# A change to a kernel

A Trainium2 kernel in raw Bass. Each change is traced through the code before it is run; then its result is given, and at the end why.

## The inputs

From the reference program:

~~~python
D_MODEL = 1024
BATCH = 1
SEQ = 256
DEPTH = 2
HEAD_DIM = 64
N_MIX_HEADS = D_MODEL // HEAD_DIM
CONV_WIDTH = D_MODEL // 4
CONV_GROUPS = CONV_WIDTH // HEAD_DIM
RET_HEADS = (N_MIX_HEADS - CONV_GROUPS) // 2
MOBA_HEADS = N_MIX_HEADS - CONV_GROUPS - RET_HEADS
RET_WIDTH = RET_HEADS * HEAD_DIM
MOBA_WIDTH = MOBA_HEADS * HEAD_DIM
IN_COLS = 4 * RET_WIDTH + 3 * MOBA_WIDTH + 3 * CONV_WIDTH
CONV_K = 3
RET_CHUNK = 128
MOBA_BLOCK = 256
MOBA_TOPK = 3
MOBA_Q_CHUNK = 16
REL_BUCKETS = 32
REL_MAX_DIST = 128
ROPE_BASE = 10000.0
D_FF = 256 * ((8 * D_MODEL // 3 + 255) // 256)
DN_ALPHA = (2.0 * DEPTH) ** 0.25
DN_BETA = (8.0 * DEPTH) ** -0.25
LN_EPS = 1e-5
F32 = jnp.float32
CTX_LEN = 256
GRID_W = 64
N_Q_HEADS = 8
N_KV_HEADS = 2
GQA_GROUP = N_Q_HEADS // N_KV_HEADS
Q_WIDTH = N_Q_HEADS * HEAD_DIM
KV_WIDTH = N_KV_HEADS * HEAD_DIM
CONV_WIDTH_2 = D_MODEL - Q_WIDTH
CONV_KERNEL = 31
IN_COLS_2 = Q_WIDTH + 2 * KV_WIDTH + 2 * CONV_WIDTH_2
Q_BLOCK = 128
def setup_inputs(seed=0):
    out = dict(first_inputs(seed))
    for name, value in second_inputs(seed + 1).items():
        if name != "x":
            out[name + "_2"] = value
    return out
def setup_inputs(seed=0):
    import zlib
    import numpy as np
    out = dict(_drawn_inputs(seed))
    spreads = {}
    factors = {'rel_bias': 3.522,
     'q_gain_2': 8.0,
     'k_gain_2': 8.0,
     'conv_b_2': 3.861,
     'ln_g_2': 4.602,
     'ln_b_2': 5.14,
     'beta_attn_2': 5.265,
     'beta_conv_2': 5.383,
     'final_g_2': 2.825}
    for name, (base, spread) in spreads.items():
        noise = np.random.default_rng([zlib.crc32(name.encode()), seed]).standard_normal(out[name].shape)
        drawn = base * np.exp(spread * noise) if base else spread * noise
        out[name] = __import__('jax').numpy.asarray(drawn.astype(out[name].dtype))
    for name, factor in factors.items():
        out[name] = (out[name] * factor).astype(out[name].dtype)
    return out
~~~

## The kernel

This version passes the check below. Parts that the changes do not touch are left out, as marked.

~~~python
from collections import namedtuple
from contextlib import ExitStack
import concourse.bass as bass
import numpy as np
from concourse import mybir
F32 = mybir.dt.float32
I32 = mybir.dt.int32
U32 = mybir.dt.uint32
ALU = mybir.AluOpType
ACT = mybir.ActivationFunctionType
AX = mybir.AxisListType.X
P = 128
D = 1024
S = 256
TT = S // P
DK = D // P
L = 2
# ... lines 18 to 35 left out
PICKS = EH * TOPK
N_EXP = EK * EK
LOW = -3.0e38
RING = 8
BESIDE = RING + TT
# ... lines 41 to 57 left out
LEFT = 26
FOUND = [(0, 0, 1), (0, 1, 2)] + [(t, 2 * q, 2 * q + 2) for t in range(TT) for q in range(4) if t + q]
UPS = 3
WS = 4
WCOL = 4096
# ... lines 63 to 69 stand in the diff
C_COS1, C_SIN1 = C_IOTA + 16, C_IOTA + 16 + TT * 32
C_COS2, C_SIN2 = C_SIN1 + TT * 32, C_SIN1 + 2 * TT * 32
C_END = C_SIN2 + TT * 32
PER_LAYER = ("inputs_loaded rows_loaded late_rows_loaded stored groups_done dve_step silu_ready gates_loaded stat_ready "
# ... lines 74 to 81 left out
        self.n, self.at = 0, {}
    def mark(self, *name):
        self.n += 1
        self.at[name] = self.n
        return 1
    def of(self, *name):
        return self.at[name]
class Banks:
    def __init__(self, pe, banks):
        self.pe, self.banks, self.i, self.read_out = pe, banks, 0, {}
# ... lines 92 to 100 left out
        self.banks, self.i = [x for x in self.in_turn() if x != b], 0
    def put_back(self, b):
        self.banks, self.i = [b] + self.in_turn(), 0
# ... lines 104 to 121 left out
def program(nc, A, out):
    with ExitStack() as ctx:
# ... lines 124 to 131 left out
        row_landed = [sem(f"row_landed{i}") for i in range(BESIDE)]
        pair_landed = [sem(f"pair_landed{i}") for i in range(PLACES)]
        first_loaded = [sem(f"first_loaded{i}") for i in range(WS)]
        raw_loaded = sem("raw_loaded")
        small_loaded = sem("small_loaded")
        gains_loaded = sem("gains_loaded")
        x_loaded = sem("x_loaded")
        cleared = sem("cleared")
        consts_loaded = sem("consts_loaded")
        mod_read = sem("mod_read")
# ... lines 142 to 156 left out
        layers = [layer_signals(l) for l in range(L)]
        first_and_last = [(one.weights_loaded[0].num, one[-1].num) for one in layers]
        def clear_layer(pool, l):
            pool.sem_clear(range(first_and_last[l][0], first_and_last[l][1] + 1))
            pool.sem_inc(cleared, 1)
        mod_dram = nc.dram_tensor("mod_dram", (L, 2, 6 * D), F32, kind="Internal").ap()
# ... lines 163 to 165 left out
        cx_dram = nc.dram_tensor("cx_dram", (P, TT * D), F32, kind="Internal").ap()
# ... lines 167 to 173 left out
        X = sbuf("X", [P, TT, D])
        W = sbuf("W", [P, WS, WCOL])
        XT = sbuf("XT", [P, DK, S])
        CT = sbuf("CT", [P, DK, S])
        ROWS = sbuf("ROWS", [P, RING, D])
# ... lines 179 to 188 left out
        XF = X[:].rearrange("p t d -> p (t d)")
        MODB = XF[0:1, 0:D]
        MODS = XF[:, D:D + 2 * MODW].rearrange("p (i n) -> p i n", i=2)
# ... lines 192 to 194 left out
        KV = sbuf("KV", [P, 2 * D])
# ... lines 196 to 198 left out
        PS = ctx.enter_context(nc.psum_tensor("PS", [P, 8, 512], F32))
        x_dram = A["x"].rearrange("o (t p) d -> p (o t) d", p=P)
# ... lines 201 to 215 left out
        def transposes(pe, s, banks, groups, name, src, n_k, sem_, base, width=P):
# ... lines 217 to 236 left out
        def first_load(sp, c, layer):
            if layer < L:
                name, n = "w_in", 512
                sp.dma_start(wslot(c, DK, n), wview(name, layer, c * 512, n)).then_inc(first_loaded[c], 16)
            else:
                name, o, n = CHUNKS2[c]
                sp.dma_start(wslot(c, DK, n), wview(name, layer - L, o, n)).then_inc(first_loaded[c], 16)
        def mod_rows(engine, l, who):
            engine.dma_start(MODR, mod_dram[l][who:who + 1, 0:2 * D].rearrange("o (k p) -> (o k) p", p=P)).then_inc(small_loaded, 16)
# ... lines 246 to 256 left out
        def raw_load(sp, l):
            sp.dma_start(RAW[0:3 * FT, :], A["ffn_conv_w"].rearrange("l k (f p) -> l (k f) p", p=P)[l]).then_inc(raw_loaded, 16)
            sp.dma_start(RAW[3 * FT:3 * FT + 6, :], A["conv_w"].rearrange("l k (f p) -> l (k f) p", p=P)[l]).then_inc(raw_loaded, 16)
# ... lines 260 to 273 left out
        def beside_slot(l, n):
            i = (l * 2 * PICKS + n) % BESIDE
            return ROWS[:, i, :] if i < RING else ACC[:, i - RING, :]
        def beside_in(engine, l, n):
            n += l * 2 * PICKS
            engine.wait_ge(row_landed[n % BESIDE], 16 * (n // BESIDE + 1))
        def left_slot(i):
            return i if i < RING else 2 + (i - RING) % (RING - 2)
        def left_in(engine, i):
            slot = left_slot(i)
            beside = (L * 2 * PICKS - LEFT - 1 - slot) // BESIDE + 1
            engine.wait_ge(row_landed[slot], 16 * (beside + (1 if i < RING else 2 + (i - RING) // (RING - 2))))
# ... lines 286 to 290 left out
        def mod_half(g):
            s0 = {LOWER: 0, UPPER: 2}[MOD_HOME[g]]
            return W[:, s0:s0 + 2, :].rearrange("p s n -> p (s n)").rearrange("p (j k n) -> p j k n", j=MODP, k=DK)
        def mod_piece(g, j):
            if MOD_HOME[g] in PIECES:
                return PIECES[MOD_HOME[g]][j].rearrange("p (k n) -> p k n", k=DK)
            return mod_half(g)[:, j]
# ... lines 298 to 304 stand in the diff
            return A["w_mod_2"][l, i * n:(i + 1) * n].rearrange("(p j k n) -> p j k n", p=P, j=MODP, k=DK)
        def mod_load_piece(sp, g, j):
            sp.dma_start(mod_piece(g, j), mod_src(g)[:, j]).then_inc(mod_landed(g), 16)
        def mod_load(sp, g):
            if MOD_HOME[g] in PIECES:
                for j in range(MODP):
                    mod_load_piece(sp, g, j)
            else:
                sp.dma_start(mod_half(g), mod_src(g)).then_inc(mod_landed(g), 16)
        def mod_bias(sp, g):
            l, i = divmod(g, MODS_N)
            sp.dma_start(mod_bias_row(g), A["b_mod_2"][l:l + 1, i * D:(i + 1) * D]).then_inc(mod_bias_loaded, 16)
        def mod_pe(pe, s, banks, groups, g):
            pe.wait_ge(mod_landed(g), 16 * sum(MODP if MOD_HOME[i] in PIECES else 1 for i in range(g + 1) if mod_landed(i) is mod_landed(g)))
            pe.wait_ge(mod_bias_loaded, 16 * max(g + 1, MOD_SETUP))
            b = banks.take(mod_read, g + 1)
            for k in range(DK + 1):
                for j in range(MODP):
                    rows = slice(32 * j, 32 * j + 32)
                    if k < DK:
                        nc.tensor.matmul(PS[rows, b, 0:MODW], SC[:, k, :], mod_piece(g, j)[:, k, :], start=k == 0, stop=False,
                                         tile_position=(0, 32 * j))
                    else:
                        ins = nc.tensor.matmul(PS[rows, b, 0:MODW], ONE[:], mod_bias_row(g)[:, j * MODW:(j + 1) * MODW], start=False, stop=True,
                                               tile_position=(0, 32 * j))
            ins.then_inc(s.groups_done, groups.mark("mod", g))
            groups.at["mod", g, "bank"] = b
        def mod_act(act, s, groups, g):
# ... lines 333 to 343 stand in the diff
            if g:
                engine.wait_ge(mod_stored[1], 32 * ((g + 1) // 2))
        GAIN = G[:, 0:2 * HD].rearrange("p (i d) -> p i d", i=2)
        MODR = G[0:16, 2 * HD:2 * HD + P]
        COLR = G[0:TAPS2 + 3, 2 * HD + P:2 * HD + P + CW2]
        LNR = G[:, 2 * HD + P + CW2:2 * HD + P + 3 * CW2].rearrange("p (i n) -> p i n", i=2)
        def stream_buffers(ph, latent):
            B = {}
            B["KTC"] = KV[:, 0:L * KVH * S].rearrange("p (l h s) -> p l h s", l=L, h=KVH)
            B["VC"] = KV[:, L * KVH * S:KV_WORDS].rearrange("p (l t n) -> p l t n", l=L, t=TT)
            B["QR"] = sbuf("QR", [P, TT, QW + 2 * KVW], at=ph)
            B["T1"] = PROD[:, 0:TT * 320].rearrange("p (t n) -> p t n", t=TT)
            B["QKT"] = sbuf("QKT", [P, 2 * D], at=ph)
            B["QT"] = B["QKT"][:, 0:D].rearrange("p (k s) -> p k s", k=QH // 2)
            B["KT"] = B["QKT"][:, D:2 * D].rearrange("p (h s) -> p h s", h=KVH)
            B["V"] = sbuf("V", [P, 2 * TT, KVW], at=ph)
# ... lines 360 to 365 left out
            B["PROJ2"] = sbuf("PROJ2", [P, 2 * D if latent else TT * QKV2], at=ph)
            B["PROJ"] = B["PROJ2"][:, 0:TT * QKV2].rearrange("p (t n) -> p t n", t=TT)
            B["COLC"] = sbuf("COLC", [P, CW2 // P, TAPS2 + 3], at=ph)
            B["MODC"] = sbuf("MODC", [P, 16], at=ph)
            B["ROW"] = [ACC[:, 0, :], ACC[:, 1, :], sbuf("ROW", [P, D], at=ph)[:]]
            AR = ROWS[:].rearrange("p k d -> p (k d)")
            B["U"] = AR[:, 0:2048].rearrange("p (j s) -> p j s", j=8)
            B["PAD"] = AR[:, 2048:2048 + 4 * (S + 2 * HALO)].rearrange("p (j s) -> p j s", j=4)
            B["PR"] = AR[:, 4096:5120].rearrange("p (i n) -> p i n", i=2)
            B["PT"] = AR[:, 5120:6144].rearrange("p (i n) -> p i n", i=2)
            B["T2"] = AR[:, 4096:4736].rearrange("p (t n) -> p t n", t=TT)
            B["Y"] = AR[:, 6144:7168].rearrange("p (t n) -> p t n", t=TT)
            B["O"] = AR[:, 7168:8192].rearrange("p (t n) -> p t n", t=TT)
            B["SC"] = [AR[:, 0:2048], AR[:, 2048:4096]]
            B["QPT"] = AR[:, 6144:8192].rearrange("p (t h s) -> p t h s", t=TT, h=EH)
            B["CAND"] = B["HOT"] = B["QR"][:].rearrange("p t n -> p (t n)")[:, 1024:1280] if latent else AR[:, 4096:6144]
            B["KPT"] = B["QR"][:].rearrange("p t n -> p (t n)")[:, 0:1024].rearrange("p (h k) -> p h k", h=EH)
            B["KEYS"] = B["PROJ2"][:, 0:1024]
            if latent:
                B["EARLY"] = [AR[:, 2 * D:4 * D], G[:, 0:2 * D], B["PROJ2"][:, 0:2 * D], KV[:, 0:2 * D]]
# ... lines 386 to 392 left out
            return B
        HEADS = [[(0, 2), (2, 4), (4, 8)], [(0, 4), (4, 8)]]
        HEADS2 = [[(0, 1), (1, 2), (2, 4), (4, 6), (6, 8)], [(0, 2), (2, 4), (4, 6), (6, 8)]]
        def heads_up_to(heads, t, h):
# ... lines 397 to 403 stand in the diff
            for j in range(CW2 // P):
                nc.tensor.transpose(PS[:, b, j * 34:j * 34 + 34], COLR[:, j * P:(j + 1) * P], ident[0:34, 0:34])
            nc.tensor.transpose(PS[:, b, 136:152], MODR, ident[0:16, 0:16]).then_inc(s.groups_done, groups.mark("cols"))
            groups.at["cols", "bank"] = b
# ... lines 408 to 418 left out
        def stream_pe_in(pe, s, banks, groups, B, beside=None, first=0, turned=0):
            for i, (c, t) in enumerate(PROJ2_ORDER):
# ... lines 421 to 428 left out
                matmul_rows(pe, b, (0, n), lambda k: XT[:, k, t * P:(t + 1) * P],
                            lambda k: wslot(c, DK, n)[:, k, :], DK).then_inc(s.groups_done, groups.mark("proj", c, t))
                groups.at["proj", c, t, "bank"] = b
            for j in range(8):
# ... lines 433 to 436 left out
                matmul_rows(pe, b, (0, S), lambda k: wslot(c, DK, 512)[:, k, (j % 4) * P:(j % 4 + 1) * P],
                            lambda k: XT[:, k, :], DK).then_inc(s.groups_done, groups.mark("u", j))
                groups.at["u", j, "bank"] = b
            if beside:
                beside(banks, 0)
# ... lines 442 to 444 left out
        def context_mixer_pe(pe, s, banks, groups, B, beside):
# ... lines 446 to 449 left out
            for i in range(n + 3):
# ... lines 451 to 484 left out
                if i >= 3:
# ... lines 486 to 489 left out
                    for kb in range(nb):
                        ins = nc.tensor.matmul(PS[:, 6 + t, h * HD:(h + 1) * HD], B["PT"][:, j % 2, kb * P:(kb + 1) * P],
                                               B["V"][:, kb, kv * HD:(kv + 1) * HD], start=(kb == 0), stop=(kb == nb - 1))
# ... lines 493 to 497 left out
            for t in range(TT):
                for c in range(2):
# ... lines 500 to 502 left out
                    matmul_rows(pe, b, (0, 512), lambda k: CT[:, 4 + k, t * P:(t + 1) * P],
# ... lines 504 to 516 left out
            for t in range(TT):
                for c in range(2):
                    b = banks.take(s.mix_read, t * 2 + c + 1)
                    matmul_rows(pe, b, (0, 512), lambda k: CT[:, k, t * P:(t + 1) * P],
                                lambda k: wslot(c, DK, 512)[:, k, :], 4).then_inc(s.groups_done, groups.mark("mix", c, t))
                    groups.at["mix", c, t, "bank"] = b
            turn_h, queries, scores = peer_pe(pe, s, banks, groups, B, HEADS, 1)
            for t in range(TT):
                turn_h(t)
# ... lines 526 to 531 stand in the diff
                for j in range(2):
                    b = banks.take(s.xT_ready, 4 + t * 2 + j + 1)
                    for k in range(4):
                        o = (4 * j + k) * P
# ... lines 536 to 538 left out
            def queries(t, u, within=None):
# ... lines 540 to 544 left out
                for h in range(h0, h1):
# ... lines 546 to 548 left out
                    ins = matmul_rows(pe, b, ((h - h0) * P, (h - h0 + 1) * P), lambda k: wslot(2 + j, DK, 512)[:, k, i * P:(i + 1) * P],
                                      lambda k: XT[:, k, t * P:(t + 1) * P], DK)
# ... lines 551 to 704 left out
        def stream_sp(sp, s, groups, B, l, who, beside=None, first=0, left=False, before=None):
# ... lines 706 to 711 left out
            def gates():
                for i in range(3):
                    sp.dma_start(B["ROW"][i], m[:, (2 + i) * D:(3 + i) * D].to_broadcast([P, D])).then_inc(s.gates_loaded, 16)
            def late_chunk(c):
                name, o, n = CHUNKS2[c]
                sp.dma_start(wslot(c % WS, DK, n), wview(name, l, o, n)).then_inc(s.weights_loaded[c % WS], 16)
            if beside:
                beside(late_chunk, gates)
            else:
                before()
                gates()
                if left:
                    sp.wait_ge(left_used, LEFT)
                    sp.dma_start(cs_dram[L - 1], H[:, 0, :]).then_inc(s.stored, 16)
# ... lines 726 to 753 left out
        def stream_act_in(act, s, groups, B, nk, beside=None, left=False, turned=0, rooted=0):
            bank = bank_for(act, s, groups)
            for i, (c, t) in enumerate(PROJ2_ORDER):
# ... lines 757 to 760 left out
                nc.scalar.copy(B["PROJ"][:, t, o:o + n], PS[:, b, 0:n]).then_inc(s.proj_ready, 1)
# ... lines 762 to 779 left out
        def context_mixer_act(act, s, groups, B, beside):
            bank = bank_for(act, s, groups)
            n, nk = TT * QH, S
            def columns_in(name, k0, beta):
                for j in range(2):
                    b = bank(name, j)
                    for k in range(2 * j, 2 * j + 2):
                        ins = nc.scalar.activation(CT[:, k0 + k, :], PS[:, b, (k % 2) * S:(k % 2 + 1) * S], ACT.Copy,
                                                   scale=B["COLC"][:, k, beta:beta + 1])
                    ins.then_inc(s.catT_ready, 1)
            for i in range(n + 2):
                if i - 1 in MOD_STEPS:
                    beside(1 + MOD_STEPS.index(i - 1))
# ... lines 793 to 807 left out
                if i >= 2:
# ... lines 809 to 812 left out
                    nc.scalar.copy(B["PT"][:, j % 2, 0:nk], PS[:, b, 0:nk]).then_inc(s.probsT_ready, 1)
# ... lines 814 to 820 left out
            for g in range(2):
                b = bank("keys", g)
                nc.scalar.copy(B["KPT"][:, 4 * g:4 * g + 4, :].rearrange("p h k -> p (h k)"), PS[:, b, :]
# ... lines 824 to 828 left out
            for t in range(TT):
                h_turned(t)
                if t == 0:
                    root(act, s, 1, 7, 1.0 / D, 1)
# ... lines 833 to 838 stand in the diff
                for j in range(2):
                    b = bank("hT", t, j)
                    nc.scalar.copy(XT[:, 4 * j:4 * j + 4, t * P:(t + 1) * P], PS[:, b, :].rearrange("p (k s) -> p k s", k=4)
                                   ).then_inc(s.xT_ready, 1)
            def queries_in(t, u):
                h0, h1 = heads[t][u]
                b = bank("pq", t, u)
                nc.scalar.copy(B["QPT"][:, t, h0:h1, :].rearrange("p h s -> p (h s)"), PS[:, b, 0:(h1 - h0) * P]
                               ).then_inc(s.picksT_ready, 1)
            def scores_in(t, u):
                h0, h1 = heads[t][u]
                for c in range(2):
                    b = bank("ps", t, u, c)
                    dst = B["SC"][t].rearrange("p (h c k) -> p h c k", c=2, k=EK)[:, h0:h1, c, :]
                    nc.scalar.copy(dst, PS[:, b, 0:(h1 - h0) * P].rearrange("p (h k) -> p h k", h=h1 - h0)).then_inc(s.score_read, 1)
# ... lines 854 to 858 left out
        def latent_mixer_act(act, s, groups, B, left):
# ... lines 860 to 869 left out
            def probs_turned(j):
# ... lines 871 to 873 left out
                nc.scalar.copy(B["PT"][:, j % 2, 0:nk], PS[:, b, 0:nk]).then_inc(s.probsT_ready, 1)
# ... lines 875 to 877 left out
            def branch_turned(name, t):
                b = bank("catT", name, t)
                k0, beta = {"O": (0, TAPS2 + 1), "Y": (4, TAPS2 + 2)}[name]
                for k in range(4):
                    ins = nc.scalar.activation(CT[:, k0 + k, t * P:(t + 1) * P], PS[:, b, k * P:(k + 1) * P], ACT.Copy,
# ... lines 883 to 905 left out
            if left:
                act.wait_ge(s.stored, 16)
# ... lines 908 to 914 left out
            for c in range(2):
                b = bank("product", "Y", 1, c)
                nc.scalar.copy(H[:, 1, c * 512:(c + 1) * 512], PS[:, b, :]).then_inc(s.y_read, 1)
# ... lines 918 to 951 left out
        def copy_h(s, t):
            nc.scalar.copy(h_of(t), H[:, t, :]).then_inc(s.h_copied, 1)
# ... lines 954 to 960 left out
        def stream_pool(pool, s, groups, B, left=False):
            if left:
                for i in range(LEFT):
                    if i >= RING:
                        pool.wait_ge(left_used, i - RING + 3)
                    else:
                        last = L * 2 * PICKS - LEFT - 1
                        pool.wait_ge(beside_used, last - (last - left_slot(i)) % BESIDE + 1)
# ... lines 969 to 1012 left out
        def stream_dve_in(dve, s, link, norms, groups, B, SRC, l, latent, stage, left=False, turned=0):
# ... lines 1014 to 1067 left out
            link(nc.vector.tensor_copy(B["V"][:, v0:v0 + TT, :], B["PROJ"][:, :, QW + KVW:QKV2]))
# ... lines 1069 to 1071 left out
                link(nc.vector.tensor_copy(B["V"][:, 0:TT, :], B["VC"][:].rearrange("p l t n -> p l (t n)")[:, bass.ds(l, 1), :].rearrange("p o n -> p (o n)").rearrange("p (t n) -> p t n", t=TT)))
# ... lines 1073 to 1090 left out
        def context_mixer_dve(dve, s, link, norms, groups, B, SRC):
# ... lines 1092 to 1135 left out
            link(nc.vector.tensor_scalar(B["ROW"][2], B["ROW"][2], 1.0, None, ALU.add))
            for t in range(TT):
# ... lines 1138 to 1144 left out
                link(nc.vector.tensor_tensor(H[:, t, :], H[:, t, :], B["ROW"][0], ALU.mult))
# ... lines 1146 to 1148 left out
                link(nc.vector.scalar_tensor_tensor(H[:, t, :], SRC[:, t, :], r[:, 0:1], B["ROW"][2], ALU.mult, ALU.mult))
                nc.vector.tensor_tensor(H[:, t, :], H[:, t, :], B["ROW"][1], ALU.add).then_inc(s.h_ready, 1)
        def latent_mixer_dve(dve, s, link, norms, groups, B, SRC):
# ... lines 1152 to 1189 left out
                link(nc.vector.scalar_tensor_tensor(H[:, t, :], SRC[:, t, :], r[:, 0:1], B["ROW"][2], ALU.mult, ALU.mult))
            def shifted_h(t):
                nc.vector.tensor_tensor(H[:, t, :], H[:, t, :], B["ROW"][1], ALU.add).then_inc(s.h_ready, 1)
# ... lines 1193 to 1211 left out
            link(nc.vector.tensor_scalar(B["ROW"][2], B["ROW"][2], 1.0, None, ALU.add))
# ... lines 1213 to 1218 left out
            link(nc.vector.tensor_tensor(H[:, 0, :], H[:, 0, :], B["ROW"][0], ALU.mult))
# ... lines 1220 to 1236 left out
                link(nc.vector.scalar_tensor_tensor(H[:, 1, :], H[:, 1, :], ri[:, 0, 1:2], B["ROW"][0], ALU.mult, ALU.mult))
# ... lines 1238 to 1325 left out
            return search_keys, search_pairs, softmax_tail
        with ExitStack() as ph:
            BC = stream_buffers(ph, False)
            CX = sbuf("CX", [P, TT, D], at=ph)
# ... lines 1330 to 1338 stand in the diff
            REL = BC["TV"][:].rearrange("p g k -> p (g k)")[0:REL_BUCKETS + 1, 0:MOBA_H]
# ... lines 1340 to 1348 stand in the diff
                pe.wait_ge(s.silu_ready, 1)
                b = banks.take(s.cols_ready, 1)
                nc.tensor.transpose(PS[:, b, 0:16], SCS, ident[0:16, 0:16]).then_inc(s.groups_done, groups.mark("sc"))
                groups.at["sc", "bank"] = b
# ... lines 1353 to 1358 left out
                for g in range(MOD_SETUP):
                    mod_pe(pe, s, banks, groups, g)
            def bias_pe(pe, banks):
                s, groups = layers[0], of_setup
                pe.wait_ge(s.late_rows_loaded, 12 * 16)
                for h in range(MOBA_H):
                    b = banks.take(s.score_read, h + 1)
                    nc.tensor.matmul(PS[:, b, 0:NB], flip, HANK[h], start=True, stop=True).then_inc(s.groups_done, groups.mark("bias", h))
                    groups.at["bias", h, "bank"] = b
            def bias_sp(sp):
                for h in range(MOBA_H):
                    for first, n, o in ((P, P, 0), (0, 2 * P, P)):
                        src = bass.AP(rel_dram, h * (2 * S - 1) + first, [[1, P], [1, n]])
                        sp.dma_start(HANK[h][:, o:o + n], src).then_inc(layers[0].late_rows_loaded, 16)
            def bias_act(act):
                s, groups = layers[0], of_setup
                for h in range(MOBA_H):
                    act.wait_ge(s.groups_done, groups.of("bias", h))
                    nc.scalar.copy(HANK[h], PS[:, groups.at["bias", h, "bank"], 0:NB]).then_inc(s.score_read, 1)
                act.wait_ge(s.score_read, MOBA_H)
                act.dma_start(bias_dram[:, 0:5 * NB], AR[:, 6 * D:6 * D + 5 * NB]).then_inc(s.stored, 16)
                act.dma_start(bias_dram[:, 5 * NB:6 * NB], HANK[5]).then_inc(s.stored, 16)
            def setup_sp(sp):
# ... lines 1382 to 1385 left out
                for g in range(MOD_SETUP):
                    mod_bias(sp, g)
                sp.dma_start(CX[:], ctx_dram).then_inc(ctx_loaded, 16)
                for g in range(MOD_SETUP):
                    mod_load(sp, g)
                small_rows(sp, 0)
                for c in range(WS):
                    first_load(sp, c, L)
                sp.wait_ge(s.groups_done, of_setup.of("mod", MOD_SETUP - 1))
                mod_bias(sp, MOD_SETUP)
                mod_load(sp, MOD_SETUP)
            def setup_act(act):
# ... lines 1398 to 1403 left out
                nc.scalar.copy(RELT, PS[0:MOBA_H, groups.at["rel", "bank"], 0:2 * S - 1]).then_inc(s.proj_ready, 1)
                act.wait_ge(s.proj_ready, 1)
                act.dma_start(rel_dram.ap(), RELT).then_inc(s.stored, 16)
# ... lines 1407 to 1421 left out
            def context_pe_cols(pe, banks):
                s, groups = layers[1], of_context
# ... lines 1424 to 1430 left out
                for g in range(MOD_SETUP):
                    pe.wait_ge(mod_read, g + 1)
                    for half in range(2):
                        o = (2 * g + half) * P
                        ins = nc.tensor.transpose(PS[:, b, o:o + P], MODS[:, g, half * P:(half + 1) * P], ident)
                ins.then_inc(s.groups_done, groups.mark("modT"))
                groups.at["modT", "bank"] = b
            def context_dve_cols(dve):
                s, groups = layers[1], of_context
                dve.wait_ge(s.groups_done, groups.of("modT"))
                for g in range(MOD_SETUP):
                    src = PS[:, groups.at["modT", "bank"], 2 * g * P:2 * (g + 1) * P].rearrange("p (h j w) -> p h j w", h=2, j=MODP)[:, :, :, 1]
                    dst = BC["MODC"][:, 8 * g:8 * g + 8].rearrange("p (j h) -> p h j", h=2)
                    nc.vector.tensor_scalar(dst, src, float(g), None, ALU.add)
                nc.vector.tensor_copy(BC["COLC"][:].rearrange("p j n -> p (j n)"), PS[:, groups.at["cols", "bank"], 0:136]).then_inc(s.cols_ready, 1)
            def context_pe(pe):
                s, groups = layers[1], of_context
                banks = Banks(pe, [0, 1, 2, 3, 4, 5])
                setup_pe(pe, banks)
                for t in range(TT):
                    stream_pe_turn(pe, s, banks, groups, BC, t)
                context_pe_cols(pe, banks)
                def beside(banks, i):
                    mod_pe(pe, s, banks, groups, MOD_SETUP + i)
                stream_pe_in(pe, s, banks, groups, BC, beside, first=1, turned=TT)
                context_mixer_pe(pe, s, banks, groups, BC, beside)
                for g in range(MOD_BESIDE, L * MODS_N):
                    mod_pe(pe, s, banks, groups, g)
                    if g == BIAS_BEHIND:
                        bias_pe(pe, banks)
            def context_sp(sp):
                s, groups = layers[1], of_context
                setup_sp(sp)
                def beside(late_chunk, gates):
                    sp.wait_ge(s.groups_done, groups.of("proj", 1, 1))
                    mod_load(sp, 4)
                    sp.wait_ge(s.groups_done, groups.of("u", 7))
                    mod_load(sp, 3)
                    sp.wait_ge(s.groups_done, groups.of("mod", 2))
# ... lines 1470 to 1517 stand in the diff
                    mod_act(act, s, groups, MOD_SETUP + i)
                setup_act(act)
                stream_act_in(act, s, groups, BC, S, beside, rooted=TT)
                act.wait_ge(consts_loaded, 16)
                context_mixer_act(act, s, groups, BC, beside)
                for g in range(MOD_BESIDE, L * MODS_N):
                    mod_act(act, s, groups, g)
                    if g == BIAS_BEHIND:
# ... lines 1526 to 1531 stand in the diff
                dve.wait_ge(consts_loaded, 16)
                dve.wait_ge(ctx_loaded, 16)
                link = dve_chain(dve, s)
                norms = norm_steps(dve, s, link)
                for t in range(TT):
                    stream_dve_stat(dve, norms, CX, t)
                    dve.wait_ge(s.stat_ready, t + 1)
                for t in range(TT):
                    stream_dve_norm(dve, s, norms, BC, CX, t)
                context_dve_cols(dve)
                dve.wait_ge(layers[0].stored, 16)
                stream_dve_in(dve, s, link, norms, groups, BC, CX, 0, False, 0, turned=TT)
                context_mixer_dve(dve, s, link, norms, groups, BC, CX)
                search_keys, search_pairs, softmax_tail = search_for(dve, s, link, BC, HEADS, False, 1)
# ... lines 1546 to 1551 left out
            def context_pool(pool):
                s, groups = layers[1], of_context
                pool.wait_ge(consts_loaded, 16)
                stream_pool(pool, s, groups, BC)
        with ExitStack() as ph:
# ... lines 1557 to 1567 left out
            QROT = CT[:].rearrange("p k s -> p (k s)")[:, 0:TT * 2 * RW].rearrange("p (t n) -> p t n", t=TT)
            SQ = CT[:].rearrange("p k s -> p (k s)")[:, 0:TT * RW].rearrange("p (t n) -> p t n", t=TT)
            RT = XT
# ... lines 1571 to 1602 left out
            def first_pe(pe):
                for l in range(L):
                    s, groups = layers[l], of_first[l]
                    banks = Banks(pe, [0, 1, 2, 3])
                    if l == 0:
# ... lines 1608 to 1610 left out
                        pe.wait_ge(x_loaded, 16)
                    else:
                        pe.wait_ge(cleared, 2)
                    pe.wait_ge(raw_loaded, 16 * 2 * (l + 1))
# ... lines 1615 to 1639 left out
                    for j in range(6):
# ... lines 1641 to 1645 left out
                        matmul_rows(pe, b, (0, S), lambda k: wslot(c % WS, DK, n)[:, k, (j % 4) * P:(j % 4 + 1) * P],
                                    lambda k: XT[:, k, :], DK).then_inc(s.groups_done, groups.mark("u", j))
# ... lines 1648 to 1757 left out
            def first_sp(sp):
                for l in range(L):
# ... lines 1760 to 1764 left out
                    else:
                        sp.wait_ge(cleared, 2)
                        sp.wait_ge(layers[0].stored, 16)
# ... lines 1768 to 1818 left out
                    if l == 0:
                        sp.wait_ge(beside_used, 2 * PICKS)
                        sp.dma_start(cs_dram[l], PROD[:]).then_inc(s.stored, 16)
            def first_act(act):
# ... lines 1823 to 1830 left out
                def h_in_psum(l):
                    if l:
                        act.wait_ge(layers[l - 1].down_read, 2 * TT)
                    nc.scalar.copy(PS[:, 6:8, :].rearrange("p n d -> p (n d)"), H[:, l, :]).then_inc(layers[l].h_copied, 1)
                for l in range(L):
# ... lines 1836 to 1841 left out
                    for i, (c, t) in enumerate(PROJ_ORDER):
# ... lines 1843 to 1846 left out
                        nc.scalar.copy(PROJ[:, t, o:o + n], PS[:, b, 0:n]).then_inc(s.proj_ready, 1)
                        if l and i == 0:
                            h_in_psum(l)
                    for j in range(6):
                        b = bank(l, "u", j)
                        nc.scalar.copy(CONV[:, j, :], PS[:, b, 0:S]).then_inc(s.conv_in_ready, 1)
# ... lines 1853 to 1855 left out
                    for j in range(3):
                        b = bank(l, "mqk", j)
                        nc.scalar.copy(MT(2 * j), PS[:, b, 0:S])
                        nc.scalar.copy(MT(2 * j + 1), PS[:, b, S:2 * S]).then_inc(s.qkT_ready, 1)
                    for j in range(3):
                        b = bank(l, "rqk", j)
                        nc.scalar.copy(RT[:, 2 * j:2 * j + 2, :].rearrange("p k s -> p (k s)"), PS[:, b, :]).then_inc(s.qkT_ready, 1)
# ... lines 1863 to 1869 left out
                    for name, k0 in (("yT", 0), ("oT", 3)):
                        for j in range(2):
                            b = bank(l, name, j)
                            n = 2 - j
                            nc.scalar.copy(CT[:, k0 + 2 * j:k0 + 2 * j + n, :].rearrange("p k s -> p (k s)"), PS[:, b, 0:n * S]).then_inc(s.catT_ready, 1)
# ... lines 1875 to 1881 left out
                    def hidden(i, r):
                        act.wait_ge(s.groups_done, of_first[l].of("up", i, 0))
                        act.wait_ge(s.conv_done, max(i, 1))
                        nc.scalar.copy(APAD[:, r, :, 2:2 + S], PS[:, 2 * r, :].rearrange("p (j s) -> p j s", j=2)).then_inc(s.up_read, 1)
# ... lines 1886 to 1899 left out
            def first_dve(dve):
# ... lines 1901 to 1903 left out
                for l in range(L):
# ... lines 1905 to 1954 left out
                    nc.vector.tensor_tensor(CT[:, 6:8, :], CT[:, 6:8, :], CONV[:, 0:2, :], ALU.mult).then_inc(s.conv_ready, 1)
# ... lines 1956 to 2008 left out
                    def norm(t, halves, i, rows):
# ... lines 2010 to 2021 left out
                        nc.vector.tensor_tensor(X[:, t, :], X[:, t, :], PROJ[:, 1, rows:rows + D], ALU.add).then_inc(s.h_ready, 1)
                    dve.wait_ge(s.late_rows_loaded, 32)
                    for t in range(TT):
# ... lines 2025 to 2030 left out
                        norm(t, lambda n: X[:, t, n * 512:(n + 1) * 512], 1 + t, 0)
# ... lines 2032 to 2074 left out
                            columns(l + 1)
                        if l + 1 == L:
                            latent_dve_head(dve, t)
            def first_pool(pool):
# ... lines 2079 to 2093 stand in the diff
                                pool.wait_ge(layers[0].stored, 16)
                            clear_layer(pool, 1 - l)
                        if l * 2 * PICKS + n >= BESIDE:
                            pool.wait_ge(beside_used, l * 2 * PICKS + n - BESIDE + 1)
# ... lines 2098 to 2100 left out
                        ).then_inc(row_landed[(l * 2 * PICKS + n) % BESIDE], 16)
        AR = ROWS[:].rearrange("p k d -> p (k d)")
        KX = AR[:, 0:2 * D].rearrange("p (t d) -> p t d", t=TT)
        KS = AR[:, 2 * D:4 * D].rearrange("p (t d) -> p t d", t=TT)
        KGATE = AR[:, 4 * D:5 * D]
        KVS = AR[:, 5 * D:5 * D + TT * 2 * KVW].rearrange("p (t n) -> p t n", t=TT)
        KD = AR[:, 6 * D:6 * D + TT * 2 * KVW].rearrange("p (t h c d) -> p t h c d", t=TT, h=KVH, c=2)
        KW = CT
# ... lines 2109 to 2116 left out
        def keys_pe_proj(pe, s, banks, groups):
            pe.wait_ge(s.xT_ready, 12)
            for t in range(TT):
                b = banks.take(s.proj_ready, 4 + t + 1)
                matmul_rows(pe, b, (0, 2 * KVW), lambda k: XT[:, k, t * P:(t + 1) * P], lambda k: KW[:, k, :], DK).then_inc(
# ... lines 2122 to 2126 left out
        def keys_sp(sp, s, B):
            sp.wait_ge(s.picks_ready, TT * EH)
            sp.wait_ge(s.stored, 16)
            for dst, src in ((KX, cx_dram.rearrange("p (t d) -> p t d", t=TT)), (KS, cs_dram.rearrange("t p d -> p t d")),
                             (KGATE, mod_dram[0, 1:2, 5 * D:6 * D].to_broadcast([P, D])),
                             (GAIN[:, 1, :], A["k_gain_2"][1:2, :].to_broadcast([P, HD])),
                             (MODR, mod_dram[1, 1:2, 0:2 * D].rearrange("o (k p) -> (o k) p", p=P)),
# ... lines 2134 to 2143 left out
        def keys_act_proj(act, s, groups):
            for t in range(TT):
                act.wait_ge(s.groups_done, groups.of("kproj", t))
                nc.scalar.copy(KVS[:, t, :], PS[:, groups.at["kproj", t, "bank"], 0:2 * KVW]).then_inc(s.proj_ready, 1)
        def keys_act_turn(act, s, groups, B):
            act.wait_ge(s.groups_done, groups.of("kT", 0))
            nc.scalar.copy(B["KTC"][:, 1], PS[:, groups.at["kT", 0, "bank"], :].rearrange("p (k s) -> p k s", k=KVH)).then_inc(s.qkT_ready, 1)
# ... lines 2151 to 2191 left out
        with ExitStack() as ph:
# ... lines 2193 to 2244 left out
            def latent_sp(sp):
                for l in range(L):
# ... lines 2247 to 2255 left out
                    sp.dma_start(B["ROW"][2], mod_dram[l][0:1, 5 * D:6 * D].to_broadcast([P, D])).then_inc(s.rows_loaded, 16)
# ... lines 2257 to 2266 left out
                for t in range(TT):
                    sp.wait_ge(final_ready, t + 1)
                    sp.dma_start(out_dram[:, t, :], X[:, t, :]).then_inc(out_stored, 16)
# ... lines 2270 to 2324 left out
            def latent_dve(dve):
                def final(t):
# ... lines 2327 to 2329 left out
                    nc.vector.scalar_tensor_tensor(X[:, t, :], X[:, t, :], r[:, 0:1], FG[:], ALU.mult, ALU.mult).then_inc(final_ready, 1)
                for l in range(L):
# ... lines 2332 to 2339 left out
                    def onto_stream(t):
# ... lines 2341 to 2343 left out
                        link(nc.vector.tensor_tensor(ACC[:, t, :], sums, B["ROW"][2], ALU.mult))
                        nc.vector.tensor_tensor(X[:, t, :], X[:, t, :], ACC[:, t, :], ALU.add).then_inc(s.sums_added, 1)
# ... lines 2346 to 2471 left out
def chunked(given):
    w = {n: by_chunk(given[n], [512] * (given[n].shape[-1] // 512)) for n in ("w_out", "w_o_2", "peer_wq_2")}
    mod = given["w_mod_2"].reshape(L, DK, P, MODS_N, MODP, MODW)
# ... lines 2475 to 2503 left out
~~~

## The check

Each version is built for the chip and then run in the instruction-level simulator with its race detector on. The run must end, and the outputs must be finite and agree with the reference within bounds. A version can fail by a data race, a semaphore race, a deadlock, NaN or inf, wrong values, a read of memory that it has not written, or a refusal by the build. The simulator fills memory that was never written with NaN and refuses most reads of bytes that still belong to an earlier tile.

## Change 1, to the kernel above

~~~diff
--- before.py
+++ after.py
@@ -63,7 +63,7 @@
 MODS_N, MODP, MODW = 6, 4, D // 4
 MOD_SETUP, MOD_BESIDE = 2, 6
 FRONT, SECOND, LOWER, UPPER, TAIL = range(5)
-MOD_HOME = [FRONT, SECOND, SECOND, UPPER, LOWER, UPPER, LOWER, TAIL, UPPER, LOWER, TAIL, UPPER]
+MOD_HOME = [FRONT, SECOND, SECOND, UPPER, LOWER, LOWER, TAIL, LOWER, UPPER, TAIL, LOWER, UPPER]
 PAIRED_ROWS = [(0, 4, TOPK), (4, TOPK, 4)]
 PAIRED = sum((a1 - a0) * nb for a0, a1, nb in PAIRED_ROWS)
 C_ID, C_FLIP, C_IOTA = 0, P, 2 * P
@@ -298,7 +298,11 @@
         def mod_landed(g):
             return mod_loaded[{FRONT: 0, LOWER: 0, UPPER: 1, SECOND: 2, TAIL: 2}[MOD_HOME[g]]]
         def mod_bias_row(g):
-            return BC["ROW"][2][0:1, :] if g == MOD_SETUP - 1 else MODB
+            return BC["ROW"][2][0:1, :] if g == MOD_SETUP - 1 or g >= MOD_BESIDE else MODB
+        def mod_rows_of(g):
+            if g < MOD_BESIDE:
+                return MODS[:, g % 2, :]
+            return BC["V"][:].rearrange("p t n -> p (t n)")[:, (g % 2) * MODW:(g % 2 + 1) * MODW]
         def mod_src(g):
             l, i = divmod(g, MODS_N)
             n = P * D * D // P
@@ -333,11 +337,11 @@
             act.wait_ge(s.groups_done, groups.of("mod", g))
             if g >= 2:
                 act.wait_ge(mod_stored[g % 2], 32 * (g // 2))
-            nc.scalar.copy(MODS[:, g % 2, :], PS[:, groups.at["mod", g, "bank"], 0:MODW]).then_inc(mod_read, 1)
+            nc.scalar.copy(mod_rows_of(g), PS[:, groups.at["mod", g, "bank"], 0:MODW]).then_inc(mod_read, 1)
             act.wait_ge(mod_read, g + 1)
             l, i = divmod(g, MODS_N)
             for who in range(2):
-                act.dma_start(mod_dram[l, who, i * D:(i + 1) * D].rearrange("(j n) -> j n", j=MODP), MODS[who:P:32, g % 2, :]
+                act.dma_start(mod_dram[l, who, i * D:(i + 1) * D].rearrange("(j n) -> j n", j=MODP), mod_rows_of(g)[who:P:32, :]
                               ).then_inc(mod_stored[g % 2], 16)
         def mod_stored_to(engine, g):
             engine.wait_ge(mod_stored[0], 32 * (g // 2 + 1))
@@ -397,7 +401,8 @@
             return sum(len(heads[i]) for i in range(t)) + sum(h0 < h for h0, _ in heads[t])
         CAT_ORDER = [("O", 0), ("Y", 0), ("Y", 1), ("O", 1)]
         CONV_STEP = 12
-        MOD_STEPS = (3, 7, 11)
+        MOD_STEPS = (4, 10)
+        MOD_BETWEEN = 3
         def stream_pe_cols(pe, s, banks, groups, stage):
             pe.wait_ge(small_loaded, 16 * (5 * (stage + 1) - 1))
             b = banks.take(s.cols_ready, 1)
@@ -526,6 +531,8 @@
                 for u in range(len(HEADS[t])):
                     queries(t, u, scores if u else None)
                 scores(t, len(HEADS[t]) - 1)
+                if t == 0:
+                    beside(banks, MOD_BETWEEN)
         def peer_pe(pe, s, banks, groups, B, heads, first=0):
             def turn_h(t):
                 pe.wait_ge(s.h_ready, t + 1)
@@ -833,6 +840,8 @@
                 for u in range(len(HEADS[t])):
                     queries_in(t, u)
                     scores_in(t, u)
+                if t == 0:
+                    beside(MOD_BETWEEN)
         def peer_act(act, s, groups, B, heads):
             bank = bank_for(act, s, groups)
             def h_turned(t):
@@ -1330,9 +1339,9 @@
             of_context = Groups()
             AR = ROWS[:].rearrange("p k d -> p (k d)")
             ACCF, HF = (x[:].rearrange("p t d -> p (t d)") for x in (ACC, H))
-            CTF, XTF = (x[:].rearrange("p k s -> p (k s)") for x in (CT, XT))
+            CTF, CXF = CT[:].rearrange("p k s -> p (k s)"), CX[:].rearrange("p t d -> p (t d)")
             PIECES = {FRONT: [AR[:, 0:2 * D], AR[:, 2 * D:4 * D], AR[:, 4 * D:6 * D], BC["QKT"][:]],
-                      SECOND: [AR[:, 6 * D:8 * D], HF, KV[:], ACCF], TAIL: [CTF, BC["QKT"][:], ACCF, XTF]}
+                      SECOND: [AR[:, 6 * D:8 * D], HF, KV[:], ACCF], TAIL: [CTF, BC["QKT"][:], ACCF, CXF]}
             VF, EIF = (BC[name][:].rearrange("p t n -> p (t n)") for name in ("V", "EI"))
             SCR = BC["BV"][:].rearrange("p h k -> p (h k)")[0:16, :]
             SCS = BC["TF"][:].rearrange("p g k -> p (g k)")[0:16, 0:P]
@@ -1340,9 +1349,9 @@
             BUCK = EIF[0:REL_BUCKETS + 1, 0:2 * S - 1]
             RELT = VF[0:MOBA_H, 0:2 * S - 1]
             NB = 3 * P
-            HANK = [AR[:, 6 * D + h * NB:6 * D + (h + 1) * NB] for h in range(5)] + [VF[:, 0:NB]]
+            HANK = [AR[:, 6 * D + h * NB:6 * D + (h + 1) * NB] for h in range(5)] + [BC["PROJ2"][:, D:D + NB]]
             of_setup = Groups()
-            BIAS_BEHIND = 7
+            BIAS_BEHIND = 8
             def setup_pe(pe, banks):
                 s, groups = layers[0], of_setup
                 pe.wait_ge(consts_loaded, 16)
@@ -1470,48 +1479,56 @@
                     mod_bias(sp, 3)
                     sp.wait_ge(s.groups_done, groups.of("mod", 3))
                     mod_bias(sp, 4)
-                    mod_load(sp, 5)
+                    late_chunk(6)
+                    late_chunk(7)
                     sp.wait_ge(s.groups_done, groups.of("mod", 4))
                     mod_bias(sp, 5)
                     late_chunk(4)
                     late_chunk(5)
-                    sp.wait_ge(s.groups_done, groups.of("mod", 5))
-                    mod_bias(sp, 6)
-                    late_chunk(6)
-                    late_chunk(7)
                     mod_stored_to(sp, 4)
                     gates()
                 stream_sp(sp, s, groups, BC, 0, 1, beside, first=1)
                 sp.wait_ge(s.groups_done, groups.of("mix", 1, TT - 1))
-                mod_load(sp, 6)
+                mod_load(sp, 5)
                 for j in range(2):
-                    mod_load_piece(sp, 7, j)
+                    mod_load_piece(sp, 6, j)
                 sp.wait_ge(s.merged_ready, 1 + TT)
-                sp.dma_start(cx_dram, CX[:].rearrange("p t d -> p (t d)")).then_inc(s.stored, 16)
+                sp.dma_start(cx_dram, CXF).then_inc(s.stored, 16)
                 sp.wait_ge(s.h_ready, TT)
-                mod_load_piece(sp, 7, 2)
+                mod_load_piece(sp, 6, 2)
+                sp.wait_ge(s.stored, 16)
+                mod_load_piece(sp, 6, 3)
+                sp.wait_ge(s.groups_done, groups.of("mod", 5))
+                mod_bias(sp, 6)
+                mod_load(sp, 7)
                 sp.wait_ge(s.groups_done, groups.of("pq", TT - 1, 1))
-                mod_load_piece(sp, 7, 3)
                 mod_load(sp, 8)
+                mod_stored_to(sp, 5)
+                sp.dma_start(X[:], x_dram).then_inc(x_loaded, 16)
                 sp.wait_ge(s.groups_done, groups.of("ps", TT - 1, 1, 1))
                 sp.wait_ge(layers[0].stored, 16)
                 bias_sp(sp)
-                for g in range(7, L * MODS_N):
-                    sp.wait_ge(s.groups_done, groups.of("mod", g - 1))
-                    mod_bias(sp, g)
-                    if g + 2 < L * MODS_N:
-                        mod_load(sp, g + 2)
-                    elif g + 2 == L * MODS_N:
-                        for c in (0, 1):
-                            first_load(sp, c, 0)
+                sp.wait_ge(s.groups_done, groups.of("mod", 6))
+                mod_bias(sp, 7)
+                mod_load(sp, 9)
+                sp.wait_ge(s.groups_done, groups.of("mod", 7))
+                mod_bias(sp, 8)
+                mod_load(sp, 10)
+                sp.wait_ge(s.groups_done, groups.of("mod", 8))
+                mod_bias(sp, 9)
+                mod_load(sp, 11)
+                sp.wait_ge(s.groups_done, groups.of("mod", 9))
+                mod_bias(sp, 10)
+                sp.wait_ge(s.groups_done, groups.of("mod", 10))
+                mod_bias(sp, 11)
+                for c in (0, 1):
+                    first_load(sp, c, 0)
                 sp.wait_ge(layers[0].stored, 3 * 16)
-                sp.wait_ge(s.groups_done, groups.of("mod", L * MODS_N - 1))
-                mod_stored_to(sp, L * MODS_N - 1)
                 raw_load(sp, 0)
-                sp.dma_start(X[:], x_dram).then_inc(x_loaded, 16)
+                sp.wait_ge(s.groups_done, groups.of("mod", 11))
                 for c in (2, 3):
                     first_load(sp, c, 0)
-                sp.wait_ge(s.stored, 16)
+                mod_stored_to(sp, 11)
             def context_act(act):
                 s, groups = layers[1], of_context
                 def beside(i):
@@ -1526,6 +1543,7 @@
                         bias_act(act)
                 for t in range(TT):
                     softmax_act(act, s, BC, t, 0, EH, 1 + t + 1)
+                mod_stored_to(act, L * MODS_N - 1)
             def context_dve(dve):
                 s, groups = layers[1], of_context
                 setup_dve(dve)
@@ -2079,15 +2097,14 @@
                 for l in range(L):
                     fetches = 2 * PICKS - (LEFT if l else 0)
                     for n in range(fetches):
+                        if l == 0 and n == 2:
+                            pool.wait_ge(raw_loaded, 16 * 2)
+                            pool.wait_ge(layers[1].groups_done, of_context.of("mod", L * MODS_N - 1))
+                            clear_layer(pool, 0)
                         if l == 0 and n in (0, 2):
                             pool.wait_ge(layers[1].picks_ready, 1 + n // 2)
-                        if l == 0 and n == 6:
-                            pool.wait_ge(layers[0].stored, 3 * 16)
                         if l == 0 and n == RING:
-                            pool.wait_ge(layers[1].groups_done, of_context.of("mod", 10))
-                        if l == 0 and n == BESIDE:
-                            pool.wait_ge(x_loaded, 16)
-                            clear_layer(pool, 0)
+                            pool.wait_ge(layers[1].groups_done, of_context.of("mod", 9))
                         if n == PICKS + 40:
                             pool.wait_ge(layers[l].groups_done, of_first[l].of("mix", 1, TT - 1))
                             if l:
~~~

### Trace

1. The hunks, in order.
- MOD_HOME: 5→LOWER, 6→TAIL, 7→LOWER, 9→TAIL, 10→LOWER. 3, 8 and 11 stay UPPER, 4 stays LOWER.
- `mod_bias_row` uses ROW[2] for g>=6; `mod_rows_of` puts rows of g>=6 in BC V.
- `mod_act` copies and stores through `mod_rows_of`.
- MOD_STEPS becomes (4, 10), and MOD_BETWEEN=3 adds `beside` after t=0 on PE and ACT.
- The last TAIL piece moves from XT to CX, HANK[5] from V to PROJ2, BIAS_BEHIND from 7 to 8.
- SP's load order changes, and X, raw and the first weights of slots 2 and 3 load earlier.
- ACT gains a final store wait.
- Pool clears layer 0 at n=2 and changes its ring waits.

2. Steps and indices. `beside(banks, 0)` gives g=2, steps 4 and 10 give g=3 and g=4, and MOD_BETWEEN gives `MOD_SETUP + 3` = 5. The tail loop runs 6 to 11, so each g occurs once. ACT makes the mod 5 call after the last `scores_in` of t=0 and PE after the last `scores(t, ...)` of t=0. Both sequences agree, so bank reuse counts on `mod_read` stay monotone (6 at g=5).

3. Landing counts. mod_loaded[0] takes g=0 (4), 4, 5, 7, 10, so the waits are 64, 80, 96, 112, 128. Issue order is the same. mod_loaded[1] takes 3, 8, 11: 16, 32, 48. mod_loaded[2] takes 1, 2, 6, 9 with four pieces each: 64, 128, 192, 256. Can two loads of one semaphore mix, a hazard the Trainium skill warns of for DMAs in flight together? 5 is issued after mix, behind mod 4; 7 after mod 5; 10 after mod 7; 8 follows 3's use, 11 follows mod 8; 9 follows mod 6. Each is issued after its predecessor has been consumed.

4. W slots. Chunks 6 and 7 enter slots 2 and 3 after mod 3, UPPER's occupant. Mod 5 no longer uses UPPER. Chunks 4 and 5 enter slots 0 and 1 after mod 4. Mod 5 overwrites slots 0 and 1 after `mix, 1, TT-1`, their last product. Mod 8 enters slots 2 and 3 after `pq, 1, 1`; queries use `wslot(2 + j)`. First weights enter 0 and 1 after mod 10, 2 and 3 after mod 11. All close.

5. Pieces. `CXF` is 2*1024 = 2048 words, and a piece needs DK*MODW = 8*256 = 2048. CX's readers: H for both t read SRC, and `wait_ge(s.h_ready, TT)` precedes; the DRAM copy reads CX, and `wait_ge(s.stored, 16)` precedes piece 3. ACC holds ROW[0] and ROW[1], whose last read is before h_ready. CT is free after mix. ROW[2]'s last read also precedes h_ready, and bias 6 comes after it.

6. Bias. g=5 is written to MODB after mod 4. Bias 6 goes to ROW[2] after mod 5, and 7 to 11 each follow the previous mod. The wait at g=6 is 16*7 = 112, exactly the seven issued. No overwrite under a reader.

7. V rows. V has 4*128 = 512 words and two halves of 256 fit. ACT writes half 0 at g=6 after `groups_done` for mod 6. The Trainium skill says matmuls complete in program order, so all PV reads of V are done. g=8 waits mod_stored[0] >= 128, covering g=0, 2, 4, 6. HANK[5] therefore had to leave V: PROJ2[1024:1408] lies within 2*768 = 1536 and beside KEYS at 0:1024. PROJ's readers finished before the mixer.

8. Early X load. `mod_stored_to(sp, 5)` waits 96 and 96: stores 0, 2, 4 and 1, 3, 5. MODS is finished. MODB was read by mod 5, completed before its copy. Do SC or ONE live in X? Their definitions are left out. `ONE[:]` is written as a tensor, unlike the views MODB and MODR; the printed lines show no overlap.

9. Deadlock. SP issues load 5 after mix, with bias 5 already issued; PE runs mod 5 between the two t. SP then waits for mod 5, which needs nothing later from SP. bias_sp needs `layers[0].stored` 16 from setup. PE runs mods 6, 7 and 8, then bias_pe; bias 7 follows mod 6, bias 8 follows mod 7. SP waits stored 48 after mod 10, and ACT's stores follow mod_act(8). Pool at n=2 waits raw_loaded 32 and mod 11, neither of which needs Pool's later fetches. No cycle.

10. The clear. Layer 0 semaphores used in setup: `stored` reached 48 and SP passed that wait before raw_load, so raw_loaded 32 orders SP. PE's waits on late_rows_loaded and score_read precede mod 11. ACT's wait on score_read precedes the stores counted in 48. DVE's wait on stored 16 precedes picks_ready. The following picks_ready wait belongs to layers[1], untouched. Increments after the clear must await `cleared`; the old clear was also later than x_loaded, so x_loaded could not have served as that gate.

11. Ring. n=0, 1 write AR 0:2048, which is SC[0], after picks_ready 1. n=2 onward is behind mod 11, raw_loaded (so the bias stores from AR 6144 up) and picks_ready 2, which covers SC[1] and CAND. ACC is last read by mod 9, behind the n=8 wait. The removed n=6 wait is implied by raw_loaded.

12. Phase boundary. x_loaded used to imply that mod 11 was read and stored. Now it implies mod 5 only. SP and ACT each end with a wait for all stores, so their first-phase work is behind V's last DMA read. PE starts with new `Banks(pe, [0, 1, 2, 3])`. Could it overwrite mod 11's bank before ACT reads it, or could DVE write a new tile over V? `cleared` gives only mod 11's completion, not its read. PE's lines before `pe.wait_ge(x_loaded, 16)`, DVE's opening lines, RAW's address and the bank number of mod 11 are left out. No printed line shows an overlap, and none fully closes it.

13. Weighing. Counts, slots and pieces all agree. The riskiest new accesses are first-phase PSUM or DVE writes against mod 11's copy and its store from V; for SP and ACT, `mod_stored_to` with 11 closes them. The forecast is a pass, with a data race at the phase boundary as the main alternative.

Verdict before the run: it passes the check (chance of passing: 62 in 100).

### Result

The version passed the check. It also gave the right result on a Trainium2 chip.

## Why change 1 passed

A near version failed with a data race:

~~~text
RaceCondition: Single-core race (core 0)
WRITE(PROJ1) without proper synchronization with prior op READ(V) that updates mod_stored0 to 176, but this WRITE only waited on mod_stored0 >= 160. The prior op is SDMA packets on HWDGE queue of Activation (qActDynamicHW) engines 0,1,2,3 (#25 on engine 0).
Prior Instruction I-7326 : ACT DMACopy wait:S[mod_read]>=11 out=[dt.float32@mod_dram_set+16384:[[256, 4], [1, 256]]] in=[dt.float32@V_set:[[16384, 4], [1, 256]]] queue=qActDynamicHW mode=Copy oob_is_err=True cce_op=AluOpType.bypass single_packet=False ant_dge_precooked=False  update:S[mod_stored0]+=16
[cut]
~~~

From that version to this one:

~~~diff
--- before.py
+++ after.py
@@ -1544,4 +1544,5 @@
                 for t in range(TT):
                     softmax_act(act, s, BC, t, 0, EH, 1 + t + 1)
+                mod_stored_to(act, L * MODS_N - 1)
             def context_dve(dve):
                 s, groups = layers[1], of_context
~~~

The delicate place is the storage of the gate rows. `mod_rows_of` now keeps the rows of g>=6 in `V`, and ACT's DMAs read them out to `mod_dram`. `V` belongs to the context phase, and its bytes are reused in the next one. The old code put a wait for all these stores ahead of the `X` load. The change loads `X` after `mod_stored_to(sp, 5)`, so `x_loaded` no longer covers the later stores.

`mod_stored_to(act, L * MODS_N - 1)` restores the order on ACT: with g=11 both semaphores must reach 192. Without it, ACT's last wait on `mod_stored[0]` is the one in `mod_act` for g=10, 32*5 = 160.

The near version's message matches. Its prior op waits `mod_read>=11`, so g=10. Output offset 16384 is layer 1, who 0, i=4, the first of g=10's two stores, which raises the semaphore to 176. The write to `PROJ1` waited only for 160. The message does not name the writer's engine; likely it is ACT's first-phase `nc.scalar.copy(PROJ[:, t, o:o + n], ...)`. The added line is the whole difference.

The deciding rule is that bytes a DMA reads may be overwritten by an engine's compute after a wait for its full completion count; a wait for a lower count of that semaphore does not show that the read is over. The count comes from the Trainium skill's DMA page, the overlap from the message.

The trace in hindsight. Steps 12 and 13 decided it: they name V's last DMA read at the phase boundary and close it for SP and ACT with the g=11 wait. The counts hold on recount: 64 to 128 on mod_loaded[0], 112 for bias 6, 96 and 96 for the stores before the `X` load, 512 words in V. Steps 8 and 12 rested on left-out lines: the places of SC and ONE, the opening lines of PE and DVE, RAW's address, the bank of mod 11. The simulator pass settles those doubts for this build in the simulator, and the chip run gave the right result. Step 12 did not identify the tile that reuses V's bytes; the message names `PROJ1`.

To carry over. When a change moves a DMA's source into a phase-local buffer and also moves an earlier gate ahead of that DMA, check that each engine writing the reused bytes in the next phase is behind the DMA's full completion count.
